# A change to a kernel

A Trainium2 kernel in raw Bass. Each change is traced through the code before it is run; then its result is given, and at the end why.

## The inputs

From the reference program:

~~~python
D_MODEL = 1024
BATCH = 1
SEQ = 256
DEPTH = 2
MOBA_HEADS = 8
HEAD_DIM = 64
MOBA_BLOCK = 256
MOBA_TOPK = 3
MOBA_Q_CHUNK = 16
MLA_HEADS = 8
MLA_Q_LORA = 384
MLA_KV_LORA = 256
MLA_NOPE = 64
MLA_ROPE = 32
MLA_V = 64
ROPE_THETA = 10000.0
DIFF_HEADS = 4
DIFF_QK = 64
DIFF_V = 2 * DIFF_QK
PLE_DIM = 256
Q_BLOCK = 128
NORM_EPS = 1e-5
NEG = -1e30
MOBA_W = MOBA_HEADS * HEAD_DIM
MLA_W = MLA_HEADS * MLA_V
DIFF_W = DIFF_HEADS * DIFF_V
DIFF_QK_W = DIFF_HEADS * 2 * DIFF_QK
IN_SIZES = (MOBA_W, MOBA_W, MOBA_W, MOBA_W,
            MLA_Q_LORA, MLA_KV_LORA, MLA_ROPE, MLA_W,
            DIFF_QK_W, DIFF_QK_W, DIFF_W, DIFF_W)
IN_WIDTH = sum(IN_SIZES)
N_BRANCH = 3
ALPHA = (2 * DEPTH) ** 0.25
BETA = (8 * DEPTH) ** -0.25
D_MIX = D_MODEL
GROUP_DIM = 64
W_A = D_MIX // 4
W_SSD = D_MIX // 2
W_CONF = D_MIX - W_A - W_SSD
A_CONV = 3
SSD_HEAD_DIM = 64
SSD_HEADS = W_SSD // SSD_HEAD_DIM
SSD_GROUPS = 2
SSD_STATE = 128
SSD_CONV = 4
SSD_CHUNK = 128
CONF_KERNEL = 31
def setup_inputs(seed=0):
    out = dict(first_inputs(seed))
    for name, value in second_inputs(seed + 1).items():
        if name != "x":
            out[name + "_2"] = value
    return out
def setup_inputs(seed=0):
    import zlib
    import numpy as np
    out = dict(_drawn_inputs(seed))
    spreads = {}
    factors = {'mla_q_norm_g': 8.0,
     'mla_kv_norm_g': 8.0,
     'diff_lambda': 2.862,
     'diff_subln_g': 8.0,
     'b_merge': 8.0,
     'conf_ln_g_2': 4.339,
     'conf_ln_b_2': 5.741,
     'norm_final_2': 8.107,
     'conv_ssd_b_2': 3.349,
     'ssd_norm_w_2': 3.432,
     'norm_ffn_2': 2.703}
    for name, (base, spread) in spreads.items():
        noise = np.random.default_rng([zlib.crc32(name.encode()), seed]).standard_normal(out[name].shape)
        drawn = base * np.exp(spread * noise) if base else spread * noise
        out[name] = __import__('jax').numpy.asarray(drawn.astype(out[name].dtype))
    for name, factor in factors.items():
        out[name] = (out[name] * factor).astype(out[name].dtype)
    return out
~~~

## The kernel

This version passes the check below. Parts that the changes do not touch are left out, as marked.

~~~python
from contextlib import ExitStack
import numpy as np
import concourse.bass as bass
from concourse import mybir
F32 = mybir.dt.float32
ACT = mybir.ActivationFunctionType
ALU = mybir.AluOpType
AX = mybir.AxisListType
P = 128
S = 256
TT = S // P
D = 1024
DT = D // P
LAYERS = 2
HEADS = 8
HD = 64
ROPE = 32
MLA_D = HD + ROPE
DIFF_HEADS = 4
ALPHA = (2 * LAYERS) ** 0.25
# ... lines 21 to 24 left out
FFE = 3584
# ... lines 26 to 31 left out
BANKS = 4
BANKS2 = 8
# ... lines 34 to 64 left out
    half = ROPE // 2
# ... lines 66 to 81 left out
class Signal:
    def __init__(self, handle, per=0):
        self.h, self.per = handle, per
# ... lines 85 to 96 stand in the diff
        return sum(o == self.owner[g] for o in self.owner[:g + 1])
    def count(self, owner):
# ... lines 99 to 114 stand in the diff
    ("aq0", "a"), ("aq1", "a"), ("ak0", "v"), ("ak1", "v"), ("av0", "a"), ("av1", "a"), ("A", 0),
    ("dq0", "a"), ("dq1", "a"), ("dk0", "v"), ("B", 0), ("dk1", "v"), ("V", 0), ("A", 1),
    ("dv0", "a"), ("dv1", "a"), ("B", 1), ("mc0", "a"), ("V", 1), ("A", 2),
# ... lines 118 to 122 left out
    ("cz0", "v"), ("cz1", "v"), ("V", 4), ("A", 5), ("dn0", "a"), ("dn1", "a"),
    ("mg0", "a"), ("mg1", "a"), ("B", 5), ("mg2", "a"), ("mg3", "a"), ("V", 5),
# ... lines 125 to 133 stand in the diff
    + [("w_in", c, 256, 8) for c in range(3232, 3232 + 1536, 256)]
    + [("w_in", 2048, 256, 8), ("w_in", 2304, 256, 8), ("w_in", 2560, 160, 8), ("w_in", 1536, 256, 8)]
    + [("w_uq", c, 192, 3) for c in range(0, 768, 192)] + [("w_ukv", 0, 1024, 2)]
    + [("w_in", c, 256, 8) for c in (1792, 2720, 2976, 4768, 5024)]
    + [x for n, w in enumerate(("w_a", "w_b", "w_c"))
# ... lines 139 to 157 left out
ORDER2 = ([("ms", "a"), ("gg", "a"), ("gv", "v"), ("xb0", "a"), ("xb1", "a"), ("dt", "v"), ("xb2", "a"), ("xb3", "a"),
# ... lines 159 to 169 left out
def build_kernel(nc, a, out):
    ctx = ExitStack()
    with ctx:
        def sb(name, shape, stack=ctx):
            return stack.enter_context(nc.sbuf_tensor(name, shape, F32))
        def sb_r(name, shape, stack=ctx):
            return stack.enter_context(nc.sbuf_tensor(name, shape, mybir.dt.float32r))
        def sem(name):
            return ctx.enter_context(nc.semaphore(name))
        def signal(name, per=0):
            return Signal(sem(name), per)
        bank = [ctx.enter_context(nc.psum_tensor(f"bank{i}", [P, 512], F32)) for i in range(8)]
        m0 = ExitStack()
        ring = sb("ring", [P, RING, SLOT], m0)
        whi = sb_r("weights_high", [P, 2, SLOT], m0)
        wlo = sb_r("weights_low", [P, 2, SLOT], m0)
        m0.close()
        ring_e = sb("ring_experts", [P, RING + 4, SLOT])
        cst = sb("cst", [P, C_END])
        xT = sb("xT", [P, DT, S])
        m0 = ExitStack()
        xh = sb_r("x_high", [P, DT, S], m0)
# ... lines 192 to 198 stand in the diff
        m1 = ExitStack()
        m0 = ExitStack()
        mh = sb_r("merged_high", [P, DT, S], m0)
        m0.close()
        aqk = sb("aqk", [P, 8, S], m1)
        dqk = sb("dqk", [P, 8, S], m1)
        m0 = ExitStack()
        ml = sb_r("merged_low", [P, DT, S], m0)
        m0.close()
# ... lines 208 to 211 left out
        qb = sb("qb", [P, HEADS, S], m1)
        kb = sb("kb", [P, HEADS, S], m1)
        mv = sb("mv", [P, TT, 512], m1)
        rot = sb("rot", [P, 2, 512], m1)
        m0 = ExitStack()
# ... lines 217 to 220 left out
        xl = sb_r("x_low", [P, DT, S], m1)
        m0 = ExitStack()
# ... lines 223 to 227 left out
        pleT = sb("pleT", [P, DT, S], m1)
        tmp = sb("tmp", [P, 2, 512], m1)
        rstd = sb("rstd", [P, 4, S], m1)
# ... lines 231 to 233 left out
        lam_p = sb("lam_p", [P, 2, HD], m1)
        lam = sb("lam", [P, 4], m1)
# ... lines 236 to 247 stand in the diff
        cat = sb("cat", [P, DT, S], m2)
        rs2 = sb("rs2", [P, 4, S], m2)
        q2 = sb("q2", [P, P2_END], m2)
        bc = q2[:, Q_BC:Q_BC + 16]
        m0 = ExitStack()
        yeh = sb_r("result_e_high", [P, D], m0)
        m0.close()
        hf = sb("hf", [P, 2, 2, S], m2)
        m0 = ExitStack()
# ... lines 257 to 283 left out
        m0 = ExitStack()
        hfh = sb_r("hidden_high", [P, 2, 2, S], m0)
        hfl = sb_r("hidden_low", [P, 2, 2, S], m0)
        m0.close()
# ... lines 288 to 291 left out
        yt = sb("yt", [P, 2, S], m3)
        hh = sb_r("h_high", [P, DT, S], m3)
# ... lines 294 to 300 stand in the diff
        put = sb_r("put", [P, S], m2)
        hd = sb("hd", [P, 512], m2)
        hdTh = sb_r("hidden_turned_high", [P, 4, P], m2)
# ... lines 304 to 309 stand in the diff
        ewl = sb_r("expert_weights_low", [P, SPLITS_E, SLOT], m2)
        m2.close()
# ... lines 312 to 327 left out
        def unit_wait(eng, n):
            eng.wait_ge(landed[n % RING].h, 16 * (n // RING + 1))
# ... lines 330 to 333 left out
        par_in = signal("params_landed", 16)
# ... lines 335 to 341 stand in the diff
                                    "probs_turned", "probsT_ready", "pv_full", "y_ready"))
# ... lines 343 to 350 left out
        mgd = signal("merged", 8)
        y_high, y_split = signal("branch_high", 3), signal("branch_low", 3)
# ... lines 353 to 359 stand in the diff
        vlink = signal("vector_step")
# ... lines 361 to 366 left out
        def views(b, n=2):
            return bank[b][:, :].rearrange("p (t s) -> p t s", t=n)
# ... lines 369 to 389 left out
        FFN_UNITS = ["gate", "up"] * 2 + ["down"] + ["gate", "up"] + ["down"] * 2
# ... lines 391 to 395 left out
        HS = FFE // 512
# ... lines 397 to 412 left out
        out_full, out_done = signal("out_rows_ready"), sem("out_written")
# ... lines 414 to 420 stand in the diff
            eng.wait_ge(e_used.h, turn * UNITS_E + s * 6 + (m + 1))
        @block.sync
        def _(sp):
# ... lines 424 to 426 left out
            for layer in range(LAYERS):
                for u, (name, c0, cols, k) in enumerate(UNITS1[layer]):
                    sp.wait_ge(*slot_freed(layer * N_UNITS1 + u))
                    src = {"p": "p", "w_a": "w_branch_a", "w_b": "w_branch_b", "w_c": "w_branch_c",
# ... lines 431 to 505 left out
        pad0, eps_set = sem("pads_cleared"), sem("eps_set")
# ... lines 507 to 514 left out
        put_full, put_ready = signal("gates_turned", 1), signal("gatesT_ready", 1)
        ye_high, ye_done = signal("result_e_high", 2), signal("result_e_out", 2)
        comb_full = signal("combine_full", 4)
        comb = signal("combined", 4)
        rt_top, rt_exp, rt_mask, rt_place, htok_full, htok_ready, htokl_ready, x_done = (
# ... lines 520 to 524 left out
        def _(pe):
# ... lines 526 to 597 left out
            def layer_body(layer):
                unit, splits = [0], [0]
                def turn_to(kind):
                    at = unit[0]
                    unit[0] += 1
                    u, before = TAKEN1[layer][at], TAKEN1[layer][at - 1]
# ... lines 604 to 611 left out
                def take_split(name, x=(xh, xl)):
# ... lines 613 to 615 left out
                    assert SPLIT1[q] == name
                    return q % 2, lo_done.at(layer, 2 * q + 1), x, full
# ... lines 618 to 624 stand in the diff
                    for t in range(2):
                        for kk in range(k):
# ... lines 627 to 630 left out
                    ins.then_inc(full.h, 1)
# ... lines 632 to 690 left out
                for name, who in ORDER1:
# ... lines 692 to 734 left out
                    elif name[:1] == "r":
                        if name == "rk":
                            G1.wait_drained(pe, layer, "mc2")
                            src, width = kr[0:MLA_D, :], S
                        else:
                            j = int(name[2])
                            G1.wait_drained(pe, layer, f"uq{j}")
                            src, width = qb[0:MLA_D, 2 * j:2 * j + 2, :], 2 * S
# ... lines 743 to 787 left out
                    elif name in ("lm", "lv"):
                        b = begin(name)
                        src, ready = (merged, r2_ready) if name == "lm" else (sq, ln_sq)
# ... lines 791 to 1041 left out
            def turn_places(turn, pair, buf, half):
                pe.wait_ge(picked.h, picked.at(pair, half + 1))
                pe.wait_ge(gates_in.h, gates_in.at(pair, half + 1))
                slots = slice(half * P, half * P + P)
                for t in range(TT):
                    pe.transpose(bank[5][:, t * P:(t + 1) * P], pick[:, buf, t, slots].bitcast(F32), ident)
                for t in range(TT):
                    ins = mm(bank[5][:, S:S + 2], pick[:, buf, t, slots].bitcast(F32), gsel[:, buf, t, :], t == 0,
                             t == TT - 1)
                ins.then_inc(put_full.h, 1)
# ... lines 1052 to 1102 left out
            def middle_step(turn, side, s):
                pe.wait_ge(mo_g.h, turn * HS + s + 2)
                project_e(turn, 10, 0, 0, side, s)
                turn_hidden(turn, s + 1)
                project_e(turn, 11, 1, 0, side, s)
                project_e(turn, 12, 0, 1, side, s)
                pe.wait_ge(hT_ready.h, turn * HS + s + 2)
                down_e(turn, 13, 1, s)
                project_e(turn, 14, 1, 1, side, s)
                down_e(turn, 15, 0, s)
            def expert(turn, pair, side, before=None, following=None, ahead=None):
                pe.wait_ge(mo_g.h, turn * HS + 1)
# ... lines 1115 to 1117 left out
                if before is not None:
                    pe.wait_ge(ye_done.h, ye_done.at(turn, 0))
                    pe.wait_ge(put_ready.h, put_ready.at(turn, 0))
                    combine(before, (0, 1, 2), (5, 6, 7))
                project_e(turn, 6, 0, 1, side)
                pe.wait_ge(hT_ready.h, turn * HS + 1)
                down_e(turn, 7, 1, first=True)
                project_e(turn, 8, 1, 1, side)
                if before is not None:
                    pe.wait_ge(comb.h, comb.at(before, 1))
                    combine(before, (3,), (5,))
                down_e(turn, 9, 0)
                if ahead is not None:
# ... lines 1131 to 1145 stand in the diff
                    pe.wait_ge(mo_g.h, turn * HS + HS)
                    project_e(turn, 40, 0, 0, following)
                    turn_hidden(turn, HS - 1)
                    project_e(turn, 41, 1, 0, following)
                    project_e(turn, 42, 0, 1, following)
                    pe.wait_ge(hT_ready.h, turn * HS + HS)
# ... lines 1152 to 1154 left out
                else:
                    turn_hidden(turn, HS - 1)
                    pe.wait_ge(hT_ready.h, turn * HS + HS)
                    down_e(turn, 40, 1)
                    down_e(turn, 41, 0)
            def finish(turn):
                pe.wait_ge(comb.h, comb.at(turn, 0))
                pe.wait_ge(ye_done.h, ye_done.at(turn, 2))
                pe.wait_ge(put_ready.h, put_ready.at(turn, 1))
# ... lines 1164 to 1172 left out
            with pe.Fori(0, OVER) as k:
                with pe.If(n_over > k):
                    pe.wait_ge(comb.h, comb.at(k + EXPERTS, 0))
# ... lines 1176 to 1186 left out
        def _(act):
            def fn(dst, src, func, **kw):
                return nc.scalar.activation(dst, src, func, **kw)
            def copy(dst, src, scale=1.0):
                return nc.scalar.activation(dst, src, ACT.Copy, scale=scale)
            def split(slot, landed_at, q_slot, free, halves=(0, 1), width=P):
                act.wait_ge(landed[slot].h, landed_at)
                for t in halves:
                    if free:
# ... lines 1196 to 1202 stand in the diff
                    if q >= 2:
                        turn, before = layer, SPLIT1[q - 2]
                    elif layer:
                        turn, before = layer - 1, SPLIT1[q - 2]
                    else:
                        return
                    if half_width(before) == S:
                        other = half_width((SPLIT1 + SPLIT1)[q]) != S
                        G1.wait_full(act, turn, before[:2] + str(int(before[2]) + (1 if other else t)))
                    elif half_width((SPLIT1 + SPLIT1)[q]) == S:
                        G1.wait_full(act, turn, before)
                    elif t == 0 and before[1] != "v":
                        act.wait_ge(used.h, layer * len(SPLIT1) + q - 1)
                    else:
                        G1.wait_full(act, turn, before)
                split(n % RING, 16 * (n // RING + 1), q % 2, free, halves, half_width((SPLIT1 + SPLIT1)[q]))
            def drain(layer, name, dst, scale=1.0, rows=slice(0, P)):
                b = G1.wait_full(act, layer, name)
                copy(dst, views(b)[rows], scale).then_inc(dr_a.h, 1)
            def drain_ple(layer, j):
                drain(layer, f"pl{j}", pleT[:, 2 * j:2 * j + 2, :])
            def inv_std(dst, src, e, log, at_log):
                fn(dst, src, ACT.Ln, bias=eps[:, e:e + 1]).then_inc(log, 1)
                act.wait_ge(log, at_log)
                return fn(dst, dst, ACT.Exp, scale=-0.5)
            def drained_at(layer, name):
                return dr_a.at(layer, G1.nth(G1.index(name)))
# ... lines 1230 to 1236 left out
            def layer_body(layer):
# ... lines 1238 to 1252 left out
                def take_y(n):
# ... lines 1254 to 1256 left out
                    copy(y[:, t0:t0 + 2, :], views(7)).then_inc(y_ready.h, 1)
                def after(name, halves=(0, 1)):
                    split1(layer, SPLIT1.index(name) + 2, halves)
                def gate_tanh(name, k):
# ... lines 1261 to 1263 left out
                    fn(tmp[:, k % 2, :], bank[b][:, :], ACT.Tanh, scale=0.5).then_inc(z_tanh.h, 1)
                def branch_high(n, c):
# ... lines 1266 to 1274 stand in the diff
                    b = G1.wait_full(act, layer, f"mg{j}")
                    if j >= 4:
                        G1.wait_drained(act, layer, f"b{'abc'[j // 4 - 1]}{j % 4}")
                    for t in range(2):
                        ins = fn(gates[:, 2 * (j % 4) + t, :], views(b)[:, t, :], ACT.Tanh, scale=0.5,
                                 bias=par2[:, 2 * j + t:2 * j + t + 1])
                    ins.then_inc(dr_a.h, 1)
                scale = HD ** -0.5
                split1(layer, 1)
                after("aq0")
                drain(layer, "aq0", aqk[:, 0:2, :], scale)
                after("aq1")
                drain(layer, "aq1", aqk[:, 2:4, :], scale)
# ... lines 1288 to 1290 left out
                drain(layer, "av0", av[:, :, 0:S])
                after("av1")
                drain(layer, "av1", av[:, :, S:512])
                after("dq0", (0,))
                exps(0)
                after("dq0", (1,))
                drain(layer, "dq0", dqk[:, 0:2, :], scale)
                after("dq1")
                drain(layer, "dq1", dqk[:, 2:4, :], scale)
                act.wait_ge(lamp.h, lamp.at(layer, 1))
                fn(lam[:, 0:2], lam[:, 0:2], ACT.Exp).then_inc(lame.h, 1)
                after("dk0")
# ... lines 1303 to 1311 stand in the diff
                take_turned(1)
                def latent(i):
                    b = G1.wait_full(act, layer, f"mc{i}")
                    copy(cq[:, 2 * i:2 * i + 2, :], views(b))
                    fn(gates[:, 2 * i:2 * i + 2, :], views(b), ACT.Square).then_inc(dr_a.h, 1)
                after("mc0")
# ... lines 1318 to 1325 left out
                copy(kr[HD:MLA_D, :], views(b)[HD:MLA_D, 1, :]).then_inc(dr_a.h, 1)
                take_turned(2)
                b = G1.wait_full(act, layer, "ms")
                inv_std(rstd[:, 0:2, :], views(b), 1, dr_a.h, drained_at(layer, "ms")).then_inc(ms_std.h, 1)
# ... lines 1330 to 1332 left out
                for j in range(4):
                    drain(layer, f"uq{j}", qb[0:MLA_D, 2 * j:2 * j + 2, :], MLA_D ** -0.5, slice(0, MLA_D))
                for j in range(4):
                    drain(layer, f"kn{j}", kb[0:HD, 2 * j:2 * j + 2, :], 1.0, slice(0, HD))
# ... lines 1337 to 1358 left out
                for n in range(2):
                    b = G1.wait_full(act, layer, f"dn{n}")
                    fn(rstd[:, 2 * n:2 * n + 2, :], views(b), ACT.Ln, bias=eps[:, 0:1]).then_inc(dr_a.h, 1)
                G1.wait_drained(act, layer, "dn1")
                fn(rstd[:, :, :], rstd[:, :, :], ACT.Exp, scale=-0.5).then_inc(dn_std.h, 1)
# ... lines 1364 to 1374 left out
                after("ba0")
                branch_high(3, 1)
                after("ba2")
                for j in range(4, 8):
                    merge_gate(j)
                after("bb0")
                after("bb2")
# ... lines 1382 to 1411 stand in the diff
                    if j < 3:
                        act.wait_ge(centred.h, centred.at(layer, j + 1))
                    else:
                        G1.wait_drained(act, layer, "lm")
# ... lines 1416 to 1422 stand in the diff
                for t in range(DT):
                    act.wait_ge(normed.h, normed.at(layer, t + 1))
                    fn(xT[:, t, :], r1[:, t, :], ACT.Identity, bias=par[:, P_LB + t:P_LB + t + 1]).then_inc(
                        x_ready.h, 1)
                    if ahead and t == 3:
                        drain_ple(layer + 1, 0)
                    if not ahead and t % 2 and t > 1:
# ... lines 1430 to 1445 left out
            def high2(m, name, halves=(0, 1)):
                i = m * SPLITS_M + SPLIT2.index(name)
                before = SPLIT2[SPLIT2.index(name) - 2]
# ... lines 1449 to 1582 left out
            def high_loop(jj, k):
                g = FFN_HEAD + 2 + k
                before = FFN_UNITS[:g - 1]
                def free(t):
                    if t == 0:
                        act.wait_ge(used.h, jj * 6 + (first_splits + len(SPLIT2) + g - 1))
                    elif before[-1] == "down":
                        act.wait_ge(ff_down.h, jj * 2 + before.count("down"))
                    else:
                        act.wait_ge(ff_full.h, jj * 4 + (len(before) - before.count("down")))
# ... lines 1593 to 1603 left out
            def high(turn, m, s=0):
# ... lines 1605 to 1607 left out
                copy(ewh[:, m % SPLITS_E, :], ring_e[:, slot_e(m), :]).then_inc(eh_done.h, 1)
            for m in range(3):
# ... lines 1610 to 1617 stand in the diff
                    act.wait_ge(xg_full.h, xg_full.at(pair, 2 * part + n + 1))
                    k = 4 * part + 2 * n
                    copy(xgh[buf][:, k:k + 2, :], views(b)).then_inc(xg_ready.h, 1)
            def tanh(turn, q, m, s=0):
                unit_used(act, turn, m, s)
                fn(ta[:, 0], views(0), ACT.Tanh, scale=0.5).then_inc(mo_t.h, 1)
            def turned(turn, q):
                act.wait_ge(hT_full.h, turn * HS + (q + 1))
                copy(hdTh[:, :, :], views(2, 4)).then_inc(hT_high.h, 1)
            def result(turn, m):
                unit_used(act, turn, m)
                act.wait_ge(put_ready.h, put_ready.at(turn, 1))
# ... lines 1630 to 1635 stand in the diff
                for m in (4, 5, 6):
                    high(turn, m)
            def middle_step(turn, s):
                turned(turn, s + 1)
                high(turn, 13, s)
                tanh(turn, s + 2, 11, s)
                for m in range(14, 19):
                    high(turn, m, s)
            def expert(turn, half, before=None, last=False, ahead=None):
                if before is not None:
                    result(before, UNITS_E + 3)
                turned(turn, 0)
                high(turn, 7)
                tanh(turn, 1, 5)
                for m in range(8, 13):
# ... lines 1651 to 1672 stand in the diff
                gathered(pair, 0, 0)
                gathered(pair, 1, 0, (4, 5))
# ... lines 1675 to 1691 left out
        def _(dve):
            link_at = [0, 0]
            def tt_(dst, x, z, op):
                return nc.vector.tensor_tensor(dst, x, z, op)
# ... lines 1696 to 1699 left out
            def stt(dst, x, s1, z, op0, op1):
                return nc.vector.scalar_tensor_tensor(out=dst, in0=x, scalar=s1, in1=z, op0=op0, op1=op1)
            turn = [0]
            def link(ins):
                link_at[0] += 1
                ins.then_inc(vlink.h, 1)
                dve.wait_ge(vlink.h, vlink.at(turn[0], link_at[0]))
            def layer_body(layer):
                def drain(name, dst):
                    b = G1.wait_full(dve, layer, name)
                    nc.vector.tensor_copy(dst, views(b)).then_inc(dr_v.h, 1)
# ... lines 1711 to 1738 left out
                def silu2(name, i, k):
                    b = G1.wait_full(dve, layer, name)
                    dve.wait_ge(z_tanh.h, z_tanh.at(layer, k + 1))
                    stt(zs[:, 2 * k:2 * k + 2, :], tmp[:, i, :].rearrange("p (t s) -> p t s", t=2), 1.0,
                        views(b), ALU.add, ALU.mult).then_inc(dr_v.h, 1)
                def gate(c):
                    stt(y[:, 4 * c:4 * c + 4, :], zs[:, 4 * c:4 * c + 4, :], 0.5, y[:, 4 * c:4 * c + 4, :],
                        ALU.mult, ALU.mult).then_inc(gated.h, 1)
                def branch_low(n, c):
# ... lines 1748 to 1757 stand in the diff
                    tt_(xl[:, pair, :], xT[:, pair, :], xh[:, pair, :].bitcast(F32), ALU.subtract).then_inc(
                        xl_ready.h, 1)
                for i in range(4):
                    dve.wait_ge(x_ready.h, x_ready.at(layer, 2 * i + 2))
                    nc.vector.tensor_copy(xh[:, 2 * i:2 * i + 2, :], xT[:, 2 * i:2 * i + 2, :]).then_inc(
# ... lines 1763 to 1765 left out
                drain("ak0", aqk[:, 4:6, :])
                drain("ak1", aqk[:, 6:8, :])
# ... lines 1768 to 1771 left out
                lv = par[:, P_LQK:P1_END].rearrange("p (a b d) -> p a b d", b=2, d=HD)
                link(tt_(lam_p[:, :, :], lv[:, :, 0, :], lv[:, :, 1, :], ALU.mult))
                nc.vector.tensor_reduce(lam[:, 0:2], lam_p[:, :, :], AX.X, ALU.add).then_inc(lamp.h, 1)
                drain("dk0", dqk[:, 4:6, :])
# ... lines 1776 to 1778 left out
                drain("dk1", dqk[:, 6:8, :])
# ... lines 1780 to 1788 left out
                def rope(name, dst, j):
# ... lines 1790 to 1792 left out
                    def table(c):
# ... lines 1794 to 1801 left out
                for j in range(4):
                    rope(f"rq{j}", qb[HD:MLA_D, 2 * j:2 * j + 2, :], j + 1).then_inc(rope_q.h, 1)
                for t in range(TT):
                    b = G1.wait_full(dve, layer, f"mv{t}")
                    nc.vector.tensor_copy(mv[:, t, :], bank[b][:, :]).then_inc(dr_v.h, 1)
# ... lines 1807 to 1818 left out
                link(stt(y[:, 8:12, :], y[:, 8:12, :], par2[:, 24:25], rstd[:, :, :], ALU.mult, ALU.mult))
# ... lines 1820 to 1824 left out
                for c, br in enumerate("abc"):
                    for j in range(4):
# ... lines 1827 to 1833 stand in the diff
                        u = tmp[:, j % 2, :].rearrange("p (t s) -> p t s", t=2)
                        stt(u, g, 1.0, views(b), ALU.add, ALU.mult).then_inc(dr_v.h, 1)
                        G1.wait_drained(dve, layer, f"b{br}{j}")
                        if c == 2:
# ... lines 1838 to 1860 stand in the diff
                    tt_(r1[:, pair, :], merged[:, pair, :], views(b)[:, 0:1, :].broadcast_to([P, 2, S]),
                        ALU.subtract).then_inc((centred if j < 3 else dr_v).h, 1)
                dve.wait_ge(ln_std.h, ln_std.at(layer, 1))
                for t in range(DT):
                    stt(r1[:, t, :], r1[:, t, :], par[:, P_LG + t:P_LG + t + 1], rstd[:, 0, :],
# ... lines 1866 to 1868 left out
            def low_part(k, n):
                dve.wait_ge(hh_ready.h, hh_ready.at(k, n + 1))
                pair = slice(2 * n, 2 * n + 2)
                tt_(hl[:, pair, :], h[:, pair, :], hh[:, pair, :].bitcast(F32), ALU.subtract).then_inc(
                    hl_ready.h, 1)
            def low2(i, t):
                n = first_units + split_at2[i]
                dve.wait_ge(hi_done.h, 2 * (first_splits + i) + t + 1)
                tt_(half_of(wlo[:, i % 2, :], t), half_of(ring[:, n % RING, :], t),
                    half_of(whi[:, i % 2, :], t).bitcast(F32), ALU.subtract).then_inc(lo_done.h, 1)
            def mixer(m):
                def drain(name):
                    return G2.wait_full(dve, m, name)
# ... lines 1882 to 2169 left out
            def middle_step(turn, s):
                turned_low(turn, s + 1)
                low(turn, 13, s)
                silu_gate(turn, s + 2)
                low(turn, 14, s)
                low(turn, 15, s)
                low(turn, 16, s)
                times_up(turn, s + 2, 14, s)
                low(turn, 17, s)
                low(turn, 18, s)
# ... lines 2180 to 2251 left out
            with dve.Fori(0, OVER) as k:
                with dve.If(n_over > k):
# ... lines 2254 to 2265 left out
                    dve.wait_ge(comb.h, comb.at(turn2, 4))
# ... lines 2267 to 2272 left out
                nc.vector.tensor_copy(h[:, 2 * n:2 * n + 2, :], views(n)).then_inc(out_full.h, 1)
        @block.gpsimd
# ... lines 2275 to 2280 stand in the diff
            nc.gpsimd.memset(ones[:, 3], 1.0 / P).then_inc(ones_set, 1)
            nc.gpsimd.memset(zeros[:, 0:256], 0.0).then_inc(w_free.h, RING)
            nc.gpsimd.memset(kr[0:HD, :], 0.0).then_inc(ones_set, 1)
            nc.gpsimd.memset(zeros[:, 256:512], 0.0).then_inc(ones_set, 1)
            def low(slot, q_slot, hi_at, width=P):
                for t in range(2):
                    pool.wait_ge(hi_done.h, hi_at + t)
                    nc.gpsimd.tensor_tensor(half_of(wlo[:, q_slot, :], t, width), half_of(ring[:, slot, :], t, width),
                                            half_of(whi[:, q_slot, :], t, width).bitcast(F32), ALU.subtract).then_inc(
# ... lines 2290 to 2330 left out
def kernel(**inputs):
# ... lines 2332 to 2334 left out
    table = constants()
# ... lines 2336 to 2342 left out
    last = np.broadcast_to(v["norm_final_2"][None], (LAYERS, D))
# ... lines 2344 to 2357 left out
~~~

## The check

Each version is built for the chip and then run in the instruction-level simulator with its race detector on. The run must end, and the outputs must be finite and agree with the reference within bounds. A version can fail by a data race, a semaphore race, a deadlock, NaN or inf, wrong values, a read of memory that it has not written, or a refusal by the build. The simulator fills memory that was never written with NaN and refuses most reads of bytes that still belong to an earlier tile.

## Change 1, to the kernel above

~~~diff
--- before.py
+++ after.py
@@ -85,12 +85,12 @@
     def at(self, turn, n):
         return turn * self.per + n
 class Groups:
-    def __init__(self, table, full, drained_a, drained_v, banks=BANKS):
-        self.banks = banks
+    def __init__(self, table, full, drained, banks=BANKS, own=None):
         self.names = [n for n, _ in table]
         self.owner = [o for _, o in table]
+        self.bank = [(own or {}).get(n, i % banks) for i, n in enumerate(self.names)]
         assert len(set(self.names)) == len(self.names)
-        self.full, self.drained = full, {"a": drained_a, "v": drained_v}
+        self.full, self.drained = full, drained
     def index(self, name):
         return self.names.index(name)
     def nth(self, g):
@@ -99,16 +99,17 @@
         return sum(o == owner for o in self.owner)
     def wait_full(self, eng, turn, name):
         eng.wait_ge(self.full.h, self.full.at(turn, self.index(name) + 1))
-        return self.index(name) % self.banks
+        return self.bank[self.index(name)]
     def wait_drained(self, eng, turn, name):
         g = self.index(name)
         s = self.drained[self.owner[g]]
         eng.wait_ge(s.h, s.at(turn, self.nth(g)))
     def wait_bank(self, eng, turn, name):
         g = self.index(name)
-        if g >= self.banks:
-            self.wait_drained(eng, turn, self.names[g - self.banks])
-        return g % self.banks
+        before = [i for i in range(g) if self.bank[i] == self.bank[g]]
+        if before:
+            self.wait_drained(eng, turn, self.names[before[-1]])
+        return self.bank[g]
 BATCHES = [("moba", 0), ("moba", 1), ("diff", 0), ("diff", 1), ("mla", 0), ("mla", 1)]
 ORDER1 = [
     ("pt", "a"), ("pl0", "a"), ("pl1", "a"), ("pl2", "a"), ("pl3", "a"),
@@ -125,9 +126,10 @@
 ] + [(f"ba{j}", "v") for j in range(4)] + [
     x for c, br in ((1, "b"), (2, "c"))
     for x in [(f"mg{4 * c + j}", "a") for j in range(4)] + [(f"b{br}{j}", "v") for j in range(4)]] + [
-    (f"ou{j}", "a") for j in range(4)] + [(f"pg{j}", "a") for j in range(4)] + [
+    (f"ou{j}", "r") for j in range(4)] + [(f"pg{j}", "v") for j in range(4)] + [
     ("lm", "v"), ("lv", "a")]
 STEPS = ("A", "B", "V")
+OWN1 = {"ou0": 0, "ou1": 1, "ou2": 2, "ou3": 3, "pg0": 4, "pg1": 5, "pg2": 6, "pg3": 7, "lm": 4, "lv": 5}
 PLE_UNITS = [("p", 0, 256, 2), ("w_ple", 0, 1024, 2)]
 REST1 = (
     [("w_in", c, 256, 8) for c in range(0, 1536, 256)]
@@ -192,7 +194,7 @@
         m0.close()
         sq = sb("sq", [P, DT, S])
         ones = sb("ones", [P, 4, P])
-        eps = sb("eps", [P, 2])
+        eps = sb("eps", [P, 3])
         zeros = ctx.enter_context(nc.sbuf_tensor("zeros", [P, 512], mybir.dt.bfloat16))
         ident = cst[:, C_IDENT:C_IDENT + P]
         ONES = {D: ones[:, 0], Q_LORA: ones[:, 1], KV_LORA: ones[:, 2], P: ones[:, 3]}
@@ -236,12 +238,12 @@
         par = sb("par", [P, P1_END], m1)
         par2 = sb("par2", [P, 32], m1)
         cn, merged = cq, dqk
-        r1, ou = qb, kb
+        r1 = qb
         peT = sc[:, :, :].rearrange("p m c -> p (m c)")[:, 0:2 * S].rearrange("p (k s) -> p k s", s=S)
         m1.close()
         m2 = ExitStack()
         m0 = ExitStack()
-        xgh1 = sb_r("gathered_high_b", [P, DT, S], m0)
+        htokh = sb_r("h_tokens_high", [P, TT, D], m0)
         htokl = sb_r("h_tokens_low", [P, TT, D], m0)
         m0.close()
         h = sb("h", [P, DT, S], m2)
@@ -294,7 +296,6 @@
         hl = sb_r("h_low", [P, DT, S], m3)
         diag = sb("conf_diagonals", [P, CONF_PE, 2, P], m3)
         m3.close()
-        htokh = sb_r("h_tokens_high", [P, TT, D], m2)
         pick = sb_r("pick", [P, 2, TT, S], m2)
         gsel = sb("gates_of_pair", [P, 2, TT, 2], m2)
         gcol = sb("gates_of_slots", [P, 2], m2)
@@ -304,6 +305,7 @@
         hdTl = sb_r("hidden_turned_low", [P, 4, P], m2)
         xgh0 = sb_r("gathered_high", [P, DT, S], m2)
         xgl0 = sb_r("gathered_low", [P, DT, S], m2)
+        xgh1 = sb_r("gathered_high_b", [P, DT, S], m2)
         xgl1 = sb_r("gathered_low_b", [P, DT, S], m2)
         xgh, xgl = (xgh0, xgh1), (xgl0, xgl1)
         ewh = sb_r("expert_weights_high", [P, SPLITS_E, SLOT], m2)
@@ -335,7 +337,8 @@
         full = signal("group_full", sum(n not in STEPS for n, _ in ORDER1))
         dr_a = signal("drained_by_scalar", sum(o == "a" for _, o in ORDER1))
         dr_v = signal("drained_by_vector", sum(o == "v" for _, o in ORDER1))
-        G1 = Groups([x for x in ORDER1 if x[0] not in STEPS], full, dr_a, dr_v)
+        r2_ready = signal("r_gated", 4)
+        G1 = Groups([x for x in ORDER1 if x[0] not in STEPS], full, {"a": dr_a, "v": dr_v, "r": r2_ready}, own=OWN1)
         nb = len(BATCHES)
         sc_full, sc_max, p_exp, p_ready, p_turned, pT_ready, pv_full, y_ready = (
             signal(n, nb) for n in ("scores_full", "scores_max", "probs_exp", "probs_ready",
@@ -353,7 +356,7 @@
         mh_ready, ml_ready = signal("merged_high_ready", 4), signal("merged_low_ready", 4)
         rh_ready, rl_ready = signal("r_high_ready", 4), signal("r_low_ready", 4)
         r_ready = signal("r_ready", 4)
-        r2_ready = signal("r_gated", 4)
+        g_tanh = signal("ple_gate_tanh", 4)
         ln_sq, ln_std, normed = (signal(n, k) for n, k in (
             ("ln_squares", 4), ("ln_std", 1), ("ln_scaled", DT)))
         centred = signal("ln_centred", 3)
@@ -414,7 +417,7 @@
         full2 = signal("group2_full", len(ORDER2))
         d2a = signal("drained2_by_scalar", sum(o == "a" for _, o in ORDER2))
         d2v = signal("drained2_by_vector", sum(o == "v" for _, o in ORDER2))
-        G2 = Groups(ORDER2, full2, d2a, d2v, BANKS2)
+        G2 = Groups(ORDER2, full2, {"a": d2a, "v": d2v}, BANKS2)
         rt_full = signal("router_full")
         over_ready = signal("over_list_ready")
         def unit_used(eng, turn, m, s=0):
@@ -618,7 +621,7 @@
                 def begin(name):
                     g = G1.index(name)
                     if g < BANKS and layer:
-                        G1.wait_drained(pe, layer - 1, [n for i, n in enumerate(G1.names) if i % BANKS == g][-1])
+                        G1.wait_drained(pe, layer - 1, [n for n, b in zip(G1.names, G1.bank) if b == g][-1])
                     return G1.wait_bank(pe, layer, name)
                 def project(name, w, x, k, m=P, wait_x=None):
                     b = begin(name)
@@ -1131,15 +1134,15 @@
                     if before is not None:
                         pe.wait_ge(comb.h, comb.at(before, 3))
                     gather(ahead, 0, ahead % 2)
-                if before is not None:
-                    pe.wait_ge(comb.h, comb.at(before, 4))
-                turn_places(turn, pair, *side)
                 if ahead is not None:
                     middle_step(turn, side, 0)
                     pe.wait_ge(xgl_ready.h, xgl_ready.at(ahead, 2))
                     gather(ahead, 1, ahead % 2)
                 with pe.Fori(0 if ahead is None else 1, HS - 2) as s:
                     middle_step(turn, side, s)
+                if before is not None:
+                    pe.wait_ge(comb.h, comb.at(before, 4))
+                turn_places(turn, pair, *side)
                 if following is not None:
                     if ahead is not None:
                         pe.wait_ge(xgl_ready.h, xgl_ready.at(ahead, 4))
@@ -1196,7 +1199,7 @@
                         free(t)
                     copy(half_of(whi[:, q_slot, :], t, width), half_of(ring[:, slot, :], t, width)).then_inc(
                         hi_done.h, 1)
-            act.wait_ge(eps_set, 2)
+            act.wait_ge(eps_set, 3)
             def split1(layer, q, halves=(0, 1)):
                 n = split_unit(layer, q)
                 def free(t):
@@ -1266,9 +1269,9 @@
                     part = slice(4 * c, 4 * c + 4)
                     act.wait_ge(gated.h, gated.at(layer, n))
                     copy(yh[:, part, :], y[:, part, :]).then_inc(y_high.h, 1)
-                def pair_high(dst, src, ready, n, done, j):
+                def pair_high(dst, b, ready, n, done, j):
                     act.wait_ge(ready.h, ready.at(layer, n))
-                    copy(dst[:, 2 * j:2 * j + 2, :], src[:, 2 * j:2 * j + 2, :]).then_inc(done.h, 1)
+                    copy(dst[:, 2 * j:2 * j + 2, :], views(b)).then_inc(done.h, 1)
                 def merge_gate(j):
                     if j:
                         after(f"mg{j}")
@@ -1303,9 +1306,8 @@
                 take_turned(0)
                 after("dk1")
                 take_y(0)
-                after("dv0", (0,))
                 exps(1)
-                after("dv0", (1,))
+                after("dv0")
                 drain(layer, "dv0", dv[:, :, 0:S])
                 after("dv1")
                 drain(layer, "dv1", dv[:, :, S:512])
@@ -1382,30 +1384,27 @@
                 for j in range(8, 12):
                     merge_gate(j)
                 after("bc0", (0,))
-                pair_high(mh, merged, mgd, 5, mh_ready, 0)
+                pair_high(mh, 4, mgd, 5, mh_ready, 0)
                 after("bc0", (1,))
-                pair_high(mh, merged, mgd, 6, mh_ready, 1)
+                pair_high(mh, 5, mgd, 6, mh_ready, 1)
                 after("bc2", (0,))
-                pair_high(mh, merged, mgd, 7, mh_ready, 2)
-                pair_high(mh, merged, mgd, 8, mh_ready, 3)
+                pair_high(mh, 6, mgd, 7, mh_ready, 2)
+                pair_high(mh, 7, mgd, 8, mh_ready, 3)
                 after("bc2", (1,))
                 for j in range(4):
                     if j:
                         after(f"ou{j - 1}", (1,))
                     if j < 3:
                         after(f"ou{j}", (0,))
-                    drain(layer, f"ou{j}", ou[:, 2 * j:2 * j + 2, :], 0.5)
                     if j:
-                        pair_high(xh, r1, r_ready, j, rh_ready, j - 1)
-                pair_high(xh, r1, r_ready, 4, rh_ready, 3)
+                        pair_high(xh, OWN1[f"ou{j - 1}"], r_ready, j, rh_ready, j - 1)
+                pair_high(xh, OWN1["ou3"], r_ready, 4, rh_ready, 3)
                 after("ou3")
                 for j in range(4):
                     if j < 2:
                         after(f"pg{j}")
                     b = G1.wait_full(act, layer, f"pg{j}")
-                    if j >= 2:
-                        act.wait_ge(r2_ready.h, r2_ready.at(layer, j - 1))
-                    fn(tmp[:, j % 2, :], bank[b][:, :], ACT.Tanh, scale=0.5).then_inc(dr_a.h, 1)
+                    fn(bank[b][:, :], bank[b][:, :], ACT.Tanh, scale=0.25).then_inc(g_tanh.h, 1)
                     if j == 2 or (j == 3 and layer == LAYERS - 1):
                         after(f"pg{j}")
                 for j in range(4):
@@ -1416,7 +1415,7 @@
                     fn(sq[:, 2 * j:2 * j + 2, :], r1[:, 2 * j:2 * j + 2, :], ACT.Square).then_inc(ln_sq.h, 1)
                 act.preload_act_table_set(LOG_EXP)
                 b = G1.wait_full(act, layer, "lv")
-                inv_std(rstd[:, 0, :], views(b)[:, 0, :], 0, dr_a.h, drained_at(layer, "lv")).then_inc(ln_std.h, 1)
+                inv_std(rstd[:, 0, :], views(b)[:, 0, :], 2, dr_a.h, drained_at(layer, "lv")).then_inc(ln_std.h, 1)
                 ahead = layer + 1 < LAYERS
                 if ahead:
                     drain(layer + 1, "pt", peT)
@@ -1610,8 +1609,8 @@
                 high(0, m)
             act.wait_ge(rt_top.h, 1)
             fn(lg[:, :, 6, 0:1], lg[:, :, 5, 0:1], ACT.Exp).then_inc(rt_exp.h, 1)
+            act.wait_ge(htok_full.h, 4)
             for n in range(4):
-                act.wait_ge(htok_full.h, n + 1)
                 copy(htokh[:, n // 2, (n % 2) * 512:(n % 2) * 512 + 512], bank[4 + n][:, :]).then_inc(htok_ready.h, 1)
             def gathered(pair, part, buf, banks=(6, 7)):
                 for n, b in enumerate(banks):
@@ -1630,6 +1629,12 @@
                 for n in range(2):
                     fn(yeh[:, n * 512:n * 512 + 512], bank[3 + n][:, :], ACT.Identity, scale=gcol[:, 0:1]).then_inc(
                         ye_high.h, 1)
+            def places(turn, half, before):
+                act.wait_ge(put_full.h, put_full.at(turn, 1))
+                if before is not None:
+                    act.wait_ge(ye_done.h, ye_done.at(turn, 0))
+                copy(gcol[:, 0:1], bank[5][:, S + half:S + half + 1])
+                copy(put[:, :], bank[5][:, 0:S]).then_inc(put_ready.h, 1)
             def first_step(turn):
                 high(turn, 3)
                 tanh(turn, 0, 1)
@@ -1651,22 +1656,20 @@
                     high(turn, m)
                 if ahead is not None:
                     gathered(ahead, 0, ahead % 2)
-                act.wait_ge(put_full.h, put_full.at(turn, 1))
-                if before is not None:
-                    act.wait_ge(ye_done.h, ye_done.at(turn, 0))
-                copy(gcol[:, 0:1], bank[5][:, S + half:S + half + 1])
-                copy(put[:, :], bank[5][:, 0:S]).then_inc(put_ready.h, 1)
                 if ahead is not None:
                     middle_step(turn, 0)
                     gathered(ahead, 1, ahead % 2)
                 with act.Fori(0 if ahead is None else 1, HS - 3 if last else HS - 1) as s:
                     middle_step(turn, s)
+                if not last:
+                    places(turn, half, before)
                 if last:
                     turned(turn, HS - 2)
                     high(turn, 37)
                     tanh(turn, HS - 1, 35)
                     for m in range(38, UNITS_E):
                         high(turn, m)
+                    places(turn, half, before)
                     turned(turn, HS - 1)
                     result(turn, UNITS_E - 1)
             def gathered_first(pair):
@@ -1748,10 +1751,10 @@
                     part = slice(4 * c, 4 * c + 4)
                     dve.wait_ge(y_high.h, y_high.at(layer, n))
                     tt_(yl[:, part, :], y[:, part, :], yh[:, part, :].bitcast(F32), ALU.subtract).then_inc(y_split.h, 1)
-                def pair_low(dst, src, high, ready, done, j):
+                def pair_low(dst, b, high, ready, done, j):
                     pair = slice(2 * j, 2 * j + 2)
                     dve.wait_ge(ready.h, ready.at(layer, j + 1))
-                    tt_(dst[:, pair, :], src[:, pair, :], high[:, pair, :].bitcast(F32), ALU.subtract).then_inc(done.h, 1)
+                    tt_(dst[:, pair, :], views(b), high[:, pair, :].bitcast(F32), ALU.subtract).then_inc(done.h, 1)
                 def x_low(i):
                     dve.wait_ge(xh_ready.h, xh_ready.at(layer, i + 1))
                     pair = slice(2 * i, 2 * i + 2)
@@ -1827,7 +1830,7 @@
                         b = G1.wait_full(dve, layer, f"b{br}{j}")
                         g = gates[:, 2 * j:2 * j + 2, :]
                         G1.wait_drained(dve, layer, f"mg{4 * c + j}")
-                        dst = merged[:, 2 * j:2 * j + 2, :]
+                        dst = views(4 + j)
                         if c == 0:
                             stt(dst, g, 1.0, views(b), ALU.add, ALU.mult).then_inc(dr_v.h, 1)
                             continue
@@ -1838,23 +1841,24 @@
                             dve.wait_ge(mgd.h, mgd.at(layer, j + 1))
                         tt_(dst, dst, u, ALU.add).then_inc(mgd.h, 1)
                         if c == 2 and j:
-                            pair_low(ml, merged, mh, mh_ready, ml_ready, j - 1)
+                            pair_low(ml, 3 + j, mh, mh_ready, ml_ready, j - 1)
                     if c == 0:
                         branch_low(3, 1)
-                pair_low(ml, merged, mh, mh_ready, ml_ready, 3)
+                pair_low(ml, 7, mh, mh_ready, ml_ready, 3)
                 for j in range(4):
-                    G1.wait_drained(dve, layer, f"ou{j}")
-                    stt(r1[:, 2 * j:2 * j + 2, :], xT[:, 2 * j:2 * j + 2, :], ALPHA, ou[:, 2 * j:2 * j + 2, :],
-                        ALU.mult, ALU.add).then_inc(r_ready.h, 1)
+                    b = G1.wait_full(dve, layer, f"ou{j}")
+                    stt(views(b), xT[:, 2 * j:2 * j + 2, :], 2 * ALPHA, views(b), ALU.mult, ALU.add).then_inc(
+                        r_ready.h, 1)
                     if j:
-                        pair_low(xl, r1, xh, rh_ready, rl_ready, j - 1)
-                pair_low(xl, r1, xh, rh_ready, rl_ready, 3)
+                        pair_low(xl, OWN1[f"ou{j - 1}"], xh, rh_ready, rl_ready, j - 1)
+                pair_low(xl, OWN1["ou3"], xh, rh_ready, rl_ready, 3)
                 for j in range(4):
+                    b = OWN1[f"pg{j}"]
+                    dve.wait_ge(g_tanh.h, g_tanh.at(layer, j + 1))
+                    u = tmp[:, j % 2, :].rearrange("p (t s) -> p t s", t=2)
+                    stt(u, views(b), 1.0, pleT[:, 2 * j:2 * j + 2, :], ALU.add, ALU.mult).then_inc(dr_v.h, 1)
                     G1.wait_drained(dve, layer, f"pg{j}")
-                    u = tmp[:, j % 2, :].rearrange("p (t s) -> p t s", t=2)
-                    link(stt(u, u, 1.0, pleT[:, 2 * j:2 * j + 2, :], ALU.add, ALU.mult))
-                    stt(merged[:, 2 * j:2 * j + 2, :], u, 0.5, r1[:, 2 * j:2 * j + 2, :], ALU.mult, ALU.add).then_inc(
-                        r2_ready.h, 1)
+                    tt_(merged[:, 2 * j:2 * j + 2, :], u, views(OWN1[f"ou{j}"]), ALU.add).then_inc(r2_ready.h, 1)
                 b = G1.wait_full(dve, layer, "lm")
                 for j in range(4):
                     pair = slice(2 * j, 2 * j + 2)
@@ -2275,6 +2279,7 @@
         def _(pool):
             nc.gpsimd.memset(eps[:, 0:1], 1e-5).then_inc(eps_set, 1)
             nc.gpsimd.memset(eps[:, 1:2], 1e-6).then_inc(eps_set, 1)
+            nc.gpsimd.memset(eps[:, 2:3], 4e-5).then_inc(eps_set, 1)
             nc.gpsimd.memset(ones[:, 0], 1.0 / D).then_inc(ones_set, 1)
             nc.gpsimd.memset(ones[:, 1], 1.0 / Q_LORA).then_inc(ones_set, 1)
             nc.gpsimd.memset(ones[:, 2], 1.0 / KV_LORA).then_inc(ones_set, 1)
~~~

### Trace

1. The hunks in order:
 - `Groups`: owners become a dict; a `bank` list may override `i % banks`; `wait_bank` waits on the last earlier group in the same bank.
 - `ORDER1`: `ou` owner becomes "r", `pg` owner "v"; `OWN1` puts ou in banks 0-3, pg in 4-7, lm in 4, lv in 5.
 - `eps` grows to [P,3]; `eps_set` reaches 3.
 - `ou` as an alias of `kb` goes; in the SBUF stack `htokh` takes the place of `xgh1` over `h`, and `xgh1` moves behind `xgl0`.
 - `r2_ready` is made earlier; `g_tanh` is new.
 - `begin` looks up the last group by bank.
 - PE and ACT: `turn_places`/`places` move behind the middle steps.
 - ACT: `pair_high` reads PSUM, ou drains go, tanh is in place at scale 0.25, lv uses eps column 2, `dv0` split is moved, `htok_full` waited to 4.
 - DVE: merge sums live in banks 4-7, r1 stays in banks 0-3 at twice its value, pg arithmetic is rewritten.

2. Scaling. Old: r1 = ALPHA·x + 0.5·ou. New bank value: 2·ALPHA·x + ou, exactly 2·r1. pg is linear in it, so tanh moves from 0.5 to 0.25. Then `stt(u, views(b), 1.0, pleT)` and `tt_(merged, u, views(OWN1[...]))` give u + 2·r1, twice the old 0.5·u + r1. The layer norm sees variance ×4, and eps 4e-5 = 4·1e-5 keeps the ratio. Column 2 is set by the Pool memset, and ACT waits `eps_set` 3 before its splits. The values agree.

3. Operand legality. The Trainium skill's PSUM page says a VectorE instruction may take one tensor input from PSUM; a second is read as zeros. c=0: g in SBUF, `views(b)` in PSUM. c>0: u is written to SBUF, then `tt_(dst, dst, u)` has one PSUM input. `pair_low`: bank minus SBUF high. ou: xT and bank. pg: bank and pleT, then u and bank. Writes to PSUM are fp32, which the page allows. No instruction has two PSUM inputs.

4. Drain counts. dr_a loses eight owners and eight increments (four ou drains, four tanhs); lv stays last. dr_v gains four: each pg `stt` increments it, in order pg0..pg3, then lm's last subtraction. That matches ORDER1. Owner "r" counts four, and r2_ready has per=4 with one increment per pg. Consistent.

5. Who frees banks 4-7 for `dst = views(4 + j)` at c=0? These banks served the attention, with y leaving bank 7 through `copy(..., views(7))`. ba uses only one branch's y, so could ACT still be reading bank 7 for the last batch when ba3 is merged? `branch_low(3, 1)` after the c=0 loop needs y_high 3, hence gated 3; the loop body is printed and holds no `gate`, so the last gate comes before the loop on DVE. It reads the last batch's y, so it needs y_ready after the bank 7 copy. Scores and probabilities precede that. The exact line is among 1820-1824, left out, but the order follows.

6. Merging on DVE: at c=1 `wait_drained` on bb{j} in dr_v exceeds ba{j}'s count, so the c=0 write is complete before `tt_(dst, dst, u)`. At c=2 there is a mgd wait. `pair_high(mh, 4, mgd, 5, ...)` reads bank 4 after mgd 5 while DVE has gone on to bank 5; `pair_low` of bank 4 waits mh_ready. No two engines share a bank.

7. pg0 goes into bank 4, where `wait_bank` finds no earlier group, so it waits on nothing. Is merged pair 0 still being read? ou0 contracts all eight tiles of mh and ml, so PE needs ml_ready 4, which follows every read of banks 4-7. The waits are in left-out lines 743-787, but those operands were needed before too. PE is in order, so pg0 comes later.

8. ou and pg. ou0 takes bank 0 after the last earlier bank 0 group, a bc group, is drained. DVE waits full, writes in place, r_ready; ACT copies bank j-1 while DVE works on bank j; `pair_low` waits rh_ready. ACT's tanh on bank 4+j waits full; DVE waits g_tanh j+1. The u read after `wait_drained(pg{j})` is a proper wait. The ou bank read in the same `tt_` was written before rh_ready, so it is complete. tmp[:, j%2] is rewritten at j+2 by the engine that read it at j, but only after `wait_drained` on pg{j+1}, whose increment DVE makes behind that read; the skill states a strict FIFO for VectorE, so this wait covers the read.

9. lm in bank 4 waits pg0's dr_v, lv in bank 5 waits pg1's. Next layer: pt at g=0 finds ou0 as bank 0's last group and waits r2_ready ≥ 1 of the previous layer, that is, after the last bank 0 read; pl0..pl2 wait 2, 3, 4. Scores in banks 4-7 need x, which follows lm and lv. For G2's first eight groups nothing waits by bank, as before, but x depends on all drains.

10. `merged` = dqk and `r1` = qb are now first written later than before, so old readers are no nearer. The pg matmuls read xh/xl, not r1; `lm` reads merged after r2_ready. The dv0 change only puts `exps(1)` ahead of a half split; PE's A1 stands before dv0 in ORDER1, and the split serves a later unit. No cycle.

11. htokh now overlays h: [P,2,1024] is 8192 bytes, like [P,8,256]. Copy n=0 would overwrite h tiles 0-1, still needed by transposes n=2; `act.wait_ge(htok_full.h, 4)` comes before the first copy. Earlier PE reads of h (router) end in order before that. Any DVE or Pool read of h still open at that time lies in left-out lines; x_done suggests the residual is taken there, but it is not shown. The old xgh1 overwrote h later. xgh1 takes 8192 bytes after xgl0, so pick..xgl0 slide down by 8192 and xgl1 keeps its address. pick then lies over the start of the m3 area, where htokh lay; it reached into that area before too.

12. Bank 5 move. PE waits `comb.at(before, 4)` in front of `turn_places`, both moved together; middle steps use banks 0-4 and gathers 6 and 7. ACT's `places` keeps its put_full and ye_done waits. Non-last: ACT's middle_step(HS-2) needs PE's following section, which comes after turn_places; turn_places needs only picks and gates. Last: tanh(HS-1) precedes `places`, and `turned(HS-1)` follows. No cycle. The next turn's combine waits put_ready.at(turn,0), and `result` waits put_ready on ACT. put's old PE readers end before put_full. The refill of pick and gsel is in left-out lines; it concerns the buffer of another pair.

13. Forecast: no printed line breaks. The riskiest access is htokh over h, closed for PE by `act.wait_ge(htok_full.h, 4)`; merged sums in banks 4-7 are closed by ml_ready and mgd. The remaining doubt is unseen readers of h and unseen guards of pick.

Verdict before the run: it passes the check (chance of passing: 77 in 100).

### Result

The version passed the check. It also gave the right result on a Trainium2 chip.

## Why change 1 passed

A near version deadlocked:

~~~text
DeadlockException: Deadlock detected!
simulate(): machine quiescent with 11 timeline(s) still parked — deadlock:
  Core 0: DVE waits for ACT, ACT waits for PE, PE waits for DVE.
  The program has branches, so an instruction said to be still to come may never run.
  Core 0: DVE is stuck at I-16956 (TensorTensor, kernel.py:1694): hiddenT_high (Sem214) is 54 and must be >= 55. ACT I-14471 (Activation, kernel.py:1194) would add 1, but comes 3 instructions after I-14467, where ACT is stuck; 5 more instructions would add to it.
[cut]
~~~

From that version to this one:

~~~diff
--- before.py
+++ after.py
@@ -1630,4 +1630,10 @@
                     fn(yeh[:, n * 512:n * 512 + 512], bank[3 + n][:, :], ACT.Identity, scale=gcol[:, 0:1]).then_inc(
                         ye_high.h, 1)
+            def places(turn, half, before):
+                act.wait_ge(put_full.h, put_full.at(turn, 1))
+                if before is not None:
+                    act.wait_ge(ye_done.h, ye_done.at(turn, 0))
+                copy(gcol[:, 0:1], bank[5][:, S + half:S + half + 1])
+                copy(put[:, :], bank[5][:, 0:S]).then_inc(put_ready.h, 1)
             def first_step(turn):
                 high(turn, 3)
@@ -1656,9 +1662,6 @@
                 with act.Fori(0 if ahead is None else 1, HS - 3 if last else HS - 1) as s:
                     middle_step(turn, s)
-                act.wait_ge(put_full.h, put_full.at(turn, 1))
-                if before is not None:
-                    act.wait_ge(ye_done.h, ye_done.at(turn, 0))
-                copy(gcol[:, 0:1], bank[5][:, S + half:S + half + 1])
-                copy(put[:, :], bank[5][:, 0:S]).then_inc(put_ready.h, 1)
+                if not last:
+                    places(turn, half, before)
                 if last:
                     turned(turn, HS - 2)
@@ -1667,4 +1670,5 @@
                     for m in range(38, UNITS_E):
                         high(turn, m)
+                    places(turn, half, before)
                     turned(turn, HS - 1)
                     result(turn, UNITS_E - 1)
~~~

The easiest place to break was the last expert turn, where `places` waits for `put_full` while PE now issues `turn_places` only after its loop. `HS` is 3584 // 512 = 7, so that loop ends with `middle_step` at s = 4. This step runs `turn_hidden(turn, 5)` and waits for `hT_ready` at turn * 7 + 6. On ACT, the last turn's loop stops one step earlier, at s = 3, and the tail's `turned(turn, HS - 2)` does the matching copy, which increments `hT_high`.

The near version ran the `put_full` wait before that tail. ACT then waited for `turn_places`; PE likely waited for `hT_ready` in its s = 4 step; DVE waited for `hT_high`. The message prints this ring: DVE needs `hiddenT_high` 55 and holds 54, and ACT's increment lies 3 instructions beyond its stall. The value 55 is 7 * 7 + 6, so it is `turned(turn, HS - 2)` of turn 7.

Here `if not last:` skips the early call, and the last turn calls `places` after `turned(turn, HS - 2)`, `tanh(turn, HS - 1, 35)` and the remaining splits, but before `turned(turn, HS - 1)`, matching PE's order. The rule comes from code and message: on in-order queues, a wait must not precede the instruction its producer depends on.

The trace in hindsight. The forecast was right. Step 12 decided it: "Last: tanh(HS-1) precedes `places`, and `turned(HS-1)` follows." It did not name `turned(turn, HS - 2)`, the copy whose order closes the ring, and step 13 ranked `htokh` over `h` as riskier. Step 5 rested on left-out lines for the last gate, step 7 for the `ml_ready` wait, step 11 for late reads of `h`, and step 12 for the refill of `pick`. The pass settles those doubts for the simulated schedule, and the chip run gave the right result.

To carry over. When a producer moves behind a loop on one engine, compare where the matching loop ends on the consumer engine, including a shortened last turn with its tail. Place the wait after every tail instruction that the producer's final loop step needs.
